# A change to a kernel

A Trainium2 kernel in raw Bass. Each change is traced through the code before it is run; then its result is given, and at the end why.

## The inputs

From the reference program:

~~~python
D_MODEL = 1024
BATCH = 1
SEQ = 256
DEPTH = 2
N_MEM = 256
HEAD_DIM = 64
N_MEM_HEADS = 4
MEM_WIDTH = N_MEM_HEADS * HEAD_DIM
CONV_WIDTH = D_MODEL - MEM_WIDTH
CONV_K = 3
N_Q_HEADS = CONV_WIDTH // HEAD_DIM
N_KV_HEADS = 4
GROUP = N_Q_HEADS // N_KV_HEADS
Q_WIDTH = N_Q_HEADS * HEAD_DIM
KV_WIDTH = N_KV_HEADS * HEAD_DIM
A_PROJ = 3 * CONV_WIDTH + MEM_WIDTH
B_PROJ = Q_WIDTH + MEM_WIDTH
WINDOW = 128
BLOCK = 128
REL_BUCKETS = 32
REL_MAX_DIST = 128
D_FF = ((8 * D_MODEL + 3 * 256 - 1) // (3 * 256)) * 256
N_A = DEPTH // 2
N_B = DEPTH - N_A
EPS = 1e-5
N_MIXERS = 2
N_ML_LAYERS = (DEPTH + 1) // 2
N_NSA_LAYERS = DEPTH // 2
RMS_EPS = 1e-6
LN_EPS = 1e-6
NEG_INF = -1e30
ML_INNER = 2 * D_MODEL
ML_HEADS = 4
ML_DH = ML_INNER // ML_HEADS
ML_CONV = 4
ML_QKV_BLK = 4
ML_NBLK = ML_INNER // ML_QKV_BLK
ML_CHUNK = 64
NSA_HEADS = 16
NSA_GROUPS = 4
NSA_HPG = NSA_HEADS // NSA_GROUPS
NSA_DK = 64
NSA_DV = 64
NSA_INNER = NSA_HEADS * NSA_DV
ROPE_DIM = NSA_DK // 4
def setup_inputs(seed=0):
    out = dict(first_inputs(seed))
    for name, value in second_inputs(seed + 1).items():
        if name != "x":
            out[name + "_2"] = value
    return out
def setup_inputs(seed=0):
    import zlib
    import numpy as np
    out = dict(_drawn_inputs(seed))
    spreads = {}
    factors = {'kv_norm': 3.934,
     'b_sinks': 6.75,
     'mem_norm': 7.967,
     'ml_conv_b_2': 3.077,
     'ml_ln_w_2': 5.395,
     'ml_skip_2': 8.0,
     'nsa_norm_2': 8.0,
     'nsa_b_gate_2': 8.0,
     'nsa_cmp_pe_2': 4.659,
     'final_norm_2': 2.957}
    for name, (base, spread) in spreads.items():
        noise = np.random.default_rng([zlib.crc32(name.encode()), seed]).standard_normal(out[name].shape)
        drawn = base * np.exp(spread * noise) if base else spread * noise
        out[name] = __import__('jax').numpy.asarray(drawn.astype(out[name].dtype))
    for name, factor in factors.items():
        out[name] = (out[name] * factor).astype(out[name].dtype)
    return out
~~~

## The kernel

This version passes the check below. Parts that the changes do not touch are left out, as marked.

~~~python
from contextlib import ExitStack
import numpy as np
import concourse.bass as bass
from concourse import mybir
F32 = mybir.dt.float32
F32R = mybir.dt.float32r
ALU = mybir.AluOpType
ACT = mybir.ActivationFunctionType
AX_X = mybir.AxisListType.X
P = 128
T = 256
D = 1024
KC = D // P
HD = 64
CONV_CH = 6
DFF = 2816
FC = DFF // P
EPS1 = 1e-5
EPS2 = 1e-6
NEG = -1e30
SCALE = HD ** -0.5
ML_HEADS = 4
ML_CH = 16
ML_SCALE = 512 ** -0.5
NCMP = 15
RING = 6
RAW = 3
AHEAD = 4
COLS = {}
_at = 0
for _name, _n in (("mem_norm", 8), ("mix0", 8), ("ffn0", 8), ("kv", 8), ("mix1", 8), ("ffn1", 8), ("final1", 8),
                  ("ml", 8), ("nsa", 8), ("final2", 8), ("aconv", 18), ("mlconv", 64), ("mlconvb", 16), ("lnw", 16),
                  ("skip", 16), ("sinks", 12), ("bif", 1), ("bgate", 48), ("pe", 64), ("cmpmask", 30), ("cmpany", 2)):
    COLS[_name] = (_at, _at + _n)
    _at += _n
NCOLS = _at
class Chunk:
    def __init__(self, u, n, bank, free):
        self.u, self.n, self.bank, self.free = u, n, bank, free
_units = 0
_chunks = []
def _plan(entries, banks):
    global _units
    out = {}
    for i, e in enumerate(entries):
        if e[0] == "out":
            out[e] = _units
            _units += 1
            continue
        bank = banks[len(out) % len(banks)] if isinstance(banks, list) else banks(e)
        last = [c.n for c in _chunks if c.bank == bank]
        c = Chunk(_units, len(_chunks), bank, last[-1] + 1 if last else 0)
        _chunks.append(c)
        out[e] = c
        _units += 2 if e[0] in ("V", "vs", "vw") else 1
    return out
def _trip(j):
    return [("u", j), ("b", j), ("c", j)]
A_PRE = [("qm", 0), ("qm", 1)] + _trip(0) + [("K", 0, 0), ("K", 0, 1), ("V", 0)]
A_FILL = [_trip(1), [("K", 1, 0), ("K", 1, 1)], _trip(2), [("V", 1)], _trip(3), _trip(4), _trip(5)]
B_PRE = [("K", 0), ("K", 1), ("V", 0), ("q", 0), ("q", 1)]
B_FILL = [[("q", i // 2 + 2)] if i % 2 == 0 else [] for i in range(12)]
N_PRE = [("kc", 0), ("kc", 1), ("vc", 0), ("vc", 1), ("ks", 0), ("ks", 1), ("kw", 0), ("kw", 1), ("vs",), ("vw",),
         ("q", 0), ("q", 1)]
N_FILL = [[e] for e in (("q", 2), ("z", 0), ("q", 3), ("z", 1), ("q", 4), ("z", 2), ("q", 5), ("z", 3), ("q", 6),
                        ("z", 4), ("q", 7), ("z", 5), ("z", 6), ("z", 7))]
FFN_ORDER = [("g", 0), ("up", 0)] + [e for k in range(FC) for e in (
    [("g", k + 1), ("up", k + 1)] if k + 1 < FC else []) + [("out", k)]]
OUT_ORDER = [("out", k) for k in range(KC)]
def _flat(fill):
    return [e for f in fill for e in f]
def _ffn_bank(e):
    return 4 + 2 * (e[1] % 2) + (e[0] == "up")
PA = _plan(A_PRE + _flat(A_FILL), [1, 3, 5, 7])
PA_OUT = _plan(OUT_ORDER, [])
PF0 = _plan(FFN_ORDER, _ffn_bank)
PB = _plan(B_PRE + _flat(B_FILL), [1, 3, 5, 7])
PB_OUT = _plan(OUT_ORDER, [])
PF1 = _plan(FFN_ORDER, _ffn_bank)
PM = _plan([("x", c) for c in range(ML_CH)], [4, 5, 6])
PM.update(_plan([("z", c) for c in range(ML_CH)], lambda e: 5 + e[1] if e[1] < 2 else (5, 3)[e[1] % 2]))
PM_OUT = _plan([("out", c) for c in range(ML_CH)], [])
PN = _plan(N_PRE, [5, 6, 7])
PN.update(_plan(_flat(N_FILL), [7]))
PN_OUT = _plan(OUT_ORDER, [])
UNITS = _units
TASKS = ([("mem", 0, i) for i in range(4)] + [("swa", 0, i) for i in range(12)]
         + [("mem", 1, i) for i in range(4)] + [("nsa", 0, i) for i in range(16)])
MEM_A, SWA, MEM_B, NSA = (0, 4), (4, 16), (16, 20), (20, 36)
DRAIN = 4
Y_A_SLOTS = [0, 1, 2, 3, 4, 6, 5, 7]
Y_FFN0 = 8
Y_B = Y_FFN0 + FC
Y_FFN1 = Y_B + 8
Y_ML = Y_FFN1 + FC
Y_N = Y_ML + ML_CH
Y_OF_PAIR = [Y_A_SLOTS.index(6), Y_A_SLOTS.index(7)] + [Y_B + i for i in range(8)] + [Y_N + i for i in range(8)]
S_FFN0, S_FFN1, S_ML = 0, FC, 2 * FC
M_FFN0 = CONV_CH
M_FFN1 = M_FFN0 + FC
M_ML = M_FFN1 + FC
M_N = M_ML + ML_CH
def swa_head(i):
    c, par = i // 2, i % 2
    return 3 * (2 * (c // 3) + par) + c % 3
def nsa_head(i):
    c, par = i // 2, i % 2
    return 4 * (2 * (c // 4) + par) + c % 4
def build(nc, xT, memT, stream, cols_d, ident_d, causal_d, bias_d, swamask_d, rope_d, perm_d, sel_d, bd_d, wif_d,
          gatew_d, w1_d, w2_d, out):
    with ExitStack() as ctx:
        def sem(name):
            return ctx.enter_context(nc.semaphore(name))
        base = (nc.sbuf_base + 63) // 64 * 64
        room = nc.sbuf_usable_end - base
        top = [0]
        def region(nbytes):
            at = top[0]
            top[0] += (nbytes + 31) // 32 * 32
            assert top[0] <= room, (top[0], room)
            return at
        def place(name, at, shape, dt=F32):
            return nc.alloc_sbuf_tensor_at(name, shape, dt, offset=base + at)
        def own(name, shape, dt=F32):
            n = int(np.prod(shape[1:])) * 4
            return place(name, region(n), shape, dt)
        raw = own("raw", [P, RAW, 1024])
        wh = own("wh", [P, RING, 1024], F32R)
        wl = own("wl", [P, RING, 1024], F32R)
        x = own("x", [P, KC, T])
        hxa = own("hxa", [P, KC, 2, T], F32R)
        xsq_at = region(8192)
        xsq = place("xsq", xsq_at, [P, KC, T])
        wif = place("wif", xsq_at, [P, 48, 36])
        R = own("R", [P, T])
        Rm = own("Rm", [P, T])
        std = own("std", [P, T])
        cols = own("cols", [P, NCOLS])
        ident = own("ident", [P, P])
        ones = own("ones", [P, P])
        causal = own("causal", [P, P])
        rope = own("rope", [P, 2, T])
        perm = own("perm", [P, P])
        sel4 = own("sel4", [4, 4, P])
        w2 = own("w2", [P, 2, HD])
        eps = own("eps", [P, 3])
        rcol = own("rcol", [P, 2])
        nmax = own("nmax", [P, 2, 6])
        sums = own("sums", [P, 2, 6])
        coef = own("coef", [P, 2, 6])
        esink = own("esink", [P, 2, 2])
        gates = own("gates", [P, 2, 48])
        gcol = own("gcol", [P, 2, 4])
        vbar = own("vbar", [P, 2])
        gwh = own("gwh", [P, KC, 48], F32R)
        gwl = own("gwl", [P, KC, 48], F32R)
        A = region(16384)
        B = region(16384)
        C = region(17792)
        Dr = region(16384)
        E = region(16384)
        F = region(12 * 384 * 4)
        y = place("y", A, [P, 8, 2, T], F32R)
        hxb = place("hxb", C, [P, KC, 2, T], F32R)
        mem = place("mem", Dr + 8192, [P, KC, T])
        hxm = place("hxm", B, [P, KC, 2, T], F32R)
        gatew = place("gatew", E + 13824, [P, KC, 48])
        qm = place("qm", Dr, [P, 8, T])
        mk = place("mk", E, [P, 2, 2, T])
        mv = place("mv", E + 4096, [P, 2, 2, T])
# ... lines 171 to 229 left out
        ps = ctx.enter_context(nc.psum_tensor("ps", [P, 8, 512], F32))
        def col(name, i=0, n=1, rows=slice(0, P)):
            a = COLS[name][0] + i
            return cols[rows, a:a + n]
# ... lines 234 to 268 left out
        def z_of(c):
            return zlo[:, c, :] if c < 8 else zhi[:, c - 8, :]
        NEEDS = {}
# ... lines 272 to 279 left out
            def __init__(self, eng, s):
                self.eng, self.sem, self.n, self.loop = eng, s, 0, 0
            def __call__(self, ins):
                ins.then_inc(self.sem, 1)
                self.n += 1
                self.eng.wait_ge(self.sem, self.n + self.loop)
# ... lines 286 to 292 left out
            def load(u, s):
                sp.wait_ge(wl_ready, u - RAW + 1)
                sp.dma_start(raw[:, s % RAW, :], stream[u]).then_inc(landed[s % RAW], 16)
            sp.dma_start(mem[:], memT).then_inc(mem_landed, 16)
            for u in range(RAW, RING):
                load(u, u)
            for dst, src in ((ident[:], ident_d), (causal[:], causal_d), (rope[:], rope_d), (perm[:], perm_d),
                             (sel4[:], sel_d), (w2[:], w2_d), (gatew[:], gatew_d)):
                sp.dma_start(dst, src).then_inc(consts_landed, 16)
            sp.dma_start(biasm[:], bias_d).then_inc(bias_landed, 16)
            sp.dma_start(swamask[:], swamask_d).then_inc(bias_landed, 16)
            with sp.Fori(1, UNITS // RING) as i:
                for s in range(RING):
                    load(RING * i + s, s)
            for u in range(UNITS // RING * RING, UNITS):
                load(u, u)
            sp.wait_ge(x_ready, 32)
            sp.dma_start(out, x[:]).then_inc(out_stored, 16)
            sp.wait_ge(out_stored, 16)
        @block.tensor
        def _(pe):
            def weights(u):
                pe.wait_ge(wl_ready, u + 1)
            def three(o, w_s, w_cols, act, hi, lo, start, stop=False):
                pe.matmul(o, wh[:, w_s, w_cols], act[hi], start=start, stop=False, skip_group_check=True)
                pe.matmul(o, wh[:, w_s, w_cols], act[lo], start=False, stop=False, skip_group_check=True)
                return pe.matmul(o, wl[:, w_s, w_cols], act[hi], start=False, stop=stop, skip_group_check=True)
            def project_to(u, s, bank, free, hx, first=None):
                if free is not None:
                    pe.wait_ge(proj_taken, free)
                weights(u)
                for k in range(KC):
                    if first is not None:
                        pe.wait_ge(lo_ready, first + k + 1)
                    mm = three(ps[:, bank, 0:T], s % RING, slice(k * P, k * P + P), hx,
                               (slice(None), k, 0), (slice(None), k, 1), start=(k == 0), stop=(k == KC - 1))
                mm.then_inc(unit_done, 1)
            def project(c, hx, first=None):
                project_to(c.u, c.u, c.bank, c.free or None, hx, first)
            def project_tokens(c, hx):
                if c.free:
                    pe.wait_ge(proj_taken, c.free)
                for half in range(2):
                    weights(c.u + half)
                    s = (c.u + half) % RING
                    for kk in range(4):
                        k = 4 * half + kk
                        wc = slice(kk * 256, kk * 256 + 256)
                        for st in range(2):
                            o = ps[:, c.bank, st * T:st * T + T]
                            tok = slice(st * P, st * P + P)
                            pe.matmul(o, hx[:, k, 0, tok], wh[:, s, wc], start=(k == 0 and st == 0), stop=False,
                                      skip_group_check=True)
                            pe.matmul(o, hx[:, k, 1, tok], wh[:, s, wc], start=False, stop=False,
                                      skip_group_check=True)
                            mm = pe.matmul(o, hx[:, k, 0, tok], wl[:, s, wc], start=False, stop=(k == KC - 1),
                                           skip_group_check=True)
                    mm.then_inc(unit_done, 1)
            def accumulate(u, s, yk, first, last):
                weights(u)
                for n in range(KC):
                    mm = three(ps[:, n // 2, n % 2 * T:n % 2 * T + T], s % RING, slice(n * P, n * P + P), y,
                               (slice(None), yk, 0), (slice(None), yk, 1), start=(first and n % 2 == 0), stop=last)
                    if last and n % 2 == 1 and n < KC - 1:
                        mm.then_inc(acc_done, 1)
                mm.then_inc(unit_done, 1)
            def sumsq(bank, n):
                for k in range(KC):
                    if k % 2 == 0:
                        pe.wait_ge(sq_ready, 4 * n + k // 2 + 1)
                    mm = pe.matmul(ps[:, bank, 0:T], ones[:], xsq[:, k, :], start=(k == 0), stop=(k == KC - 1))
                mm.then_inc(sumsq_ready, 1)
            def turn_r(r, norm, bank):
                pe.wait_ge(rms_ready, norm + 1)
                for st in range(2):
                    mm = pe.transpose(ps[:, bank, st:st + 1], r[0:1, st * P:st * P + P], ident[0:1, 0:1])
                mm.then_inc(rrow_turned, 1)
            def attend(a, b, plan, fills, hx):
                for i in range(a, b + DRAIN):
                    if i < b:
                        scores(i)
                    if i - a < len(fills):
                        fill(i - a, plan, fills, hx)
                    if a <= i - 2 < b:
                        turn(i - 2)
                    if a <= i - 3 < b:
                        head(i - 3)
            def fill(i, plan, fills, hx):
                for e in fills[i]:
                    if plan is PN and i >= 1 and fills[i - 1][0][0] == "q":
                        pe.wait_ge(q_roped, 5 + fills[i - 1][0][1])
                    if e[0] == "V":
                        project_tokens(plan[e], hxm)
                    else:
                        project(plan[e], hxm if e[0] == "K" else hx)
                    if plan is PN and e[0] == "q":
                        rope_turn(4 + e[1], 7, T)
            def scores(t):
                kind, layer, i = TASKS[t]
                c, par = i // 2, i % 2
                rows = slice(HD * par, HD * par + HD)
                if t >= 2:
                    pe.wait_ge(exp_ready, t - 1)
                pe.wait_ge(proj_taken, NEEDS[kind, layer, c])
                sa = ps[:, 2 * (t % 2), :]
                sb = ps[:, 2 * (t % 2) + 1, :]
                if kind == "mem":
                    qc = (6 + c) if layer == 1 else c
                    for st in range(2):
                        mm = pe.matmul(sa[:, st * T:st * T + T], qm[rows, qc, st * P:st * P + P],
                                       mk[rows, layer, c, :], start=True, stop=True)
                elif kind == "swa":
                    for st in range(2):
                        mm = pe.matmul(sa[:, st * P:st * P + P + st * P], qm[rows, c, st * P:st * P + P],
                                       kb[rows, c // 3, 0:P + st * P], start=True, stop=True)
                else:
                    pe.wait_ge(q_roped, 5 + c)
                    kc = c // 4
                    for st in range(2):
                        tok = slice(st * P, st * P + P)
                        o = slice(st * P, st * P + P + st * P)
                        pe.matmul(sa[:, o], nqr[rows, c, tok], ks[rows, kc, 0:P + st * P], start=True, stop=True)
                        pe.matmul(sb[:, o], nqr[rows, c, tok], kw[rows, kc, 0:P + st * P], start=True, stop=True)
                        mm = pe.matmul(sa[:, 384 + NCMP * st:384 + NCMP * st + NCMP], nq[rows, c, tok],
                                       kcmp[rows, kc, :], start=True, stop=True)
                mm.then_inc(scores_ready, 1)
            def turn(t):
                kind, layer, i = TASKS[t]
                pe.wait_ge(probs_ready, t + 1)
                if t >= 1:
                    pe.wait_ge(pT_copied, t)
                    if TASKS[t - 1][0] == "nsa":
                        pe.wait_ge(pT2_copied, t - NSA[0])
                pr = prob[:, t % 3, :]
                if kind == "mem":
                    for st in range(2):
                        for mt in range(2):
                            mm = pe.transpose(ps[:, 4, mt * T + st * P:mt * T + st * P + P],
                                              pr[:, st * T + mt * P:st * T + mt * P + P], ident[:])
                else:
                    for b in range(2 if kind == "nsa" else 1):
                        for k in range(3):
                            mm = pe.transpose(ps[:, 4 + b, k * P:k * P + P],
                                              pr[:, b * 416 + k * P:b * 416 + k * P + P], ident[:])
                    if kind == "nsa":
                        for st in range(2):
                            mm = pe.transpose(ps[0:NCMP, 4 + st, 384:512],
                                              pr[:, 384 + NCMP * st:384 + NCMP * st + NCMP], ident[:])
                mm.then_inc(turned, 1)
            def head(t):
                kind, layer, i = TASKS[t]
                c, par = i // 2, i % 2
                pe.wait_ge(pT_copied, t + 1)
                pair = t // 2
                if par == 0 and kind == "nsa" and c >= 1:
                    pe.wait_ge(prod_ready, M_N + c)
                elif par == 0 and pair >= 1:
                    pe.wait_ge(y_ready, Y_OF_PAIR[pair - 1] + 1)
                rows = slice(HD * par, HD * par + HD)
                o = ps[rows, 6, 0:T]
                o1 = ps[rows, 6, P:T]
                pt = pT[:, t % 2, :]
                if kind == "mem":
                    if layer == 0:
                        pe.wait_ge(proj_taken, PA["V", 0].n + 1)
                    h = i
                    for mt in range(2):
                        mm = pe.matmul(o, mv[:, layer, mt, h * HD:h * HD + HD], pt[:, mt * T:mt * T + T],
                                       start=(mt == 0), stop=(mt == 1))
                elif kind == "swa":
                    g = 2 * (c // 3) + par
                    pe.matmul(o, vb[:, 0, g * HD:g * HD + HD], pt[:, 0:T], start=True, stop=False)
                    mm = pe.matmul(o1, vb[:, 1, g * HD:g * HD + HD], pt[:, T:T + P], start=False, stop=True)
                else:
                    pe.wait_ge(pT2_copied, t - NSA[0] + 1)
                    g = 2 * (c // 4) + par
                    gc = slice(g * HD, g * HD + HD)
                    pe.matmul(o, vs[:, 0, gc], pt[:, 0:T], start=True, stop=False)
                    pe.matmul(o1, vs[:, 1, gc], pt[:, T:T + P], start=False, stop=False)
                    pe.matmul(o, vw[:, 0, gc], pt[:, 512:512 + T], start=False, stop=False)
                    pe.matmul(o1, vw[:, 1, gc], pt[:, 512 + T:896], start=False, stop=False)
                    cmp_p = pt[0:NCMP, :].rearrange("p (s c) -> p s c", s=2)[:, :, 384:512]
                    mm = pe.matmul(o, vcmp[:, g, :], cmp_p, start=False, stop=True)
                mm.then_inc(head_out, 1)
            def out_project(plan, y0, slots):
                for k in range(KC):
                    pe.wait_ge(y_ready, y0 + k + 1)
                    accumulate(plan["out", k], plan["out", k], slots[k], k == 0, k == KC - 1)
# ... lines 481 to 516 left out
            pe.wait_ge(proj_taken, PF0["g", 0].n)
            out_project(PA_OUT, 0, Y_A_SLOTS)
            ffn(PF0, 2, Y_FFN0, 2)
            project(PB["K", 0], hxb, 24)
# ... lines 521 to 525 left out
            project(PB["q", 1], hxa)
            attend(SWA[0], MEM_B[1], PB, B_FILL, hxa)
            pe.wait_ge(proj_taken, PF1["g", 0].n)
            out_project(PB_OUT, Y_B, range(KC))
            ffn(PF1, 4, Y_FFN1, 5)
            sumsq(0, 5)
            def qkv(c):
                pe.wait_ge(xconv_ready, c + 1)
                if c >= 2:
                    pe.wait_ge(qk_copied, c - 1)
                pe.matmul(ps[:, c % 2, 0:T], bdqk[:, 0, c, :], xconv[:, c, :], start=True, stop=True)
                pe.matmul(ps[:, c % 2, T:2 * T], bdqk[:, 1, c, :], xconv[:, c, :], start=True, stop=True)\
                    .then_inc(qk_ready, 1)
                if c >= 1:
                    pe.wait_ge(vT_copied, c)
                pe.matmul(ps[:, 2, 0:T], bdv[:, c, :], xpad[:, c % 2, 3:T + 3], start=True, stop=True)\
                    .then_inc(vT_ready, 1)
# ... lines 543 to 607 left out
            def ml_var(h):
                pe.wait_ge(m_den, h + 1)
                pe.wait_ge(m_sq, h + 1)
                for c in range(4):
                    mm = pe.matmul(ps[:, 4, T:2 * T], ones[:], h_sq[:, c, :], start=(c == 0), stop=(c == 3))
                mm.then_inc(m_var, 1)
            def gate_chunks(a, b):
                for c in range(a, min(b, ML_CH)):
                    project(PM["z", c], hxa)
# ... lines 617 to 629 left out
            def rope_turn(r, bank, at):
                e = (("ks", 0), ("ks", 1), ("kw", 0), ("kw", 1))[r] if r < 4 else ("q", r - 4)
                pe.wait_ge(proj_taken, PN[e].n + 1)
                if 2 <= r < 6:
                    pe.wait_ge(q_roped, r - 1)
                src = (ks[:, 0, :], ks[:, 1, :], kw[:, 0, :], kw[:, 1, :])[r] if r < 4 else nq[:, r - 4, :]
                pe.matmul(ps[:, bank, at:at + T], perm[:], src, start=True, stop=True).then_inc(q_turned, 1)
            def compress(kv, t0, t1):
                if t0 == 0:
                    pe.wait_ge(blk_ready, kv + 1)
                for t in range(t0, t1):
                    mm = pe.matmul(ps[:, 1 + kv, 0:4 * NCMP], w1[:, kv, t, :],
                                   blk[:, kv, t, :, :].rearrange("p g c -> p (g c)"), start=(t == 0), stop=(t == 15))
                if t1 == 16:
                    mm.then_inc(h1_sum, 1)
# ... lines 645 to 654 left out
                    else:
                        mm = pe.matmul(ps[0:NCMP, 4, HD + g * HD:2 * HD + g * HD], h1g, w2[:, 1, :],
                                       start=True, stop=True)
                mm.then_inc(cmp_sum, 1)
            for j, e in enumerate(N_PRE):
                if e[0] in ("vs", "vw"):
                    project_tokens(PN[e], hxa)
                else:
                    project(PN[e], hxa, 56 if j == 0 else None)
                if j == 1:
                    sumsq(0, 7)
                if j == 2:
                    turn_r(R, 7, 4)
                    pe.wait_ge(w1_landed, 16)
                if 4 <= j < 8:
                    compress(0, 4 * (j - 4), 4 * (j - 3))
                if 8 <= j:
                    compress(1, 4 * (j - 8), 4 * (j - 7))
                if 5 <= j <= 8:
                    rope_turn(j - 5, 3 * ((j - 5) % 2), 0)
                if j == 9:
                    pe.wait_ge(gw_ready, 1)
                    pe.wait_ge(proj_taken, PN["vs",].n + 1)
                    for st in range(2):
                        tok = slice(st * P, st * P + P)
                        for k in range(KC):
                            o = ps[:, 4, 64 + st * 48:64 + st * 48 + 48]
                            pe.matmul(o, hxa[:, k, 0, tok], gwh[:, k, :], start=(k == 0), stop=False)
                            pe.matmul(o, hxa[:, k, 1, tok], gwh[:, k, :], start=False, stop=False)
                            mm = pe.matmul(o, hxa[:, k, 0, tok], gwl[:, k, :], start=False, stop=(k == KC - 1))
                    mm.then_inc(glog_done, 1)
                if j == 11:
                    rope_turn(4, 0, 0)
                    pe.wait_ge(glog_ready, 1)
                    compress_out(0)
            rope_turn(5, 3, 0)
            compress_out(1)
            pe.wait_ge(cmp_ready, 2)
            pe.wait_ge(q_roped, 6)
            attend(*NSA, PN, N_FILL, hxa)
            out_project(PN_OUT, Y_N, range(KC))
            sumsq(0, 8)
        @block.scalar
        def _(act):
            link = Chain(act, act_chain)
            def split(v):
                if v >= RING:
                    act.wait_ge(unit_done, v - RING + 1)
                act.wait_ge(landed[v % RAW], 16 * (v // RAW + 1))
                act.activation(wh[:, v % RING, :], raw[:, v % RAW, :], ACT.Copy).then_inc(wh_ready, 1)
            def ahead(u):
                if u + AHEAD < UNITS:
                    split(u + AHEAD)
            def ahead_in_loop(i, s):
                v = s + AHEAD
                act.wait_ge(unit_done, RING * i + (v - RING + 1))
                act.wait_ge(landed[v % RAW], 32 * i + 16 * (v // RAW + 1))
                act.activation(wh[:, v % RING, :], raw[:, v % RAW, :], ACT.Copy).then_inc(wh_ready, 1)
            def ahead_of(c, e):
                ahead(c.u)
                if e[0] in ("V", "vs", "vw"):
                    ahead(c.u + 1)
            def squares(src, rnd=None):
                for p in range(4):
                    if rnd is not None:
                        act.wait_ge(x_ready, 4 * rnd + p + 1)
                    act.activation(xsq[:, 2 * p:2 * p + 2, :], src[:, 2 * p:2 * p + 2, :], ACT.Square)\
                        .then_inc(sq_ready, 1)
            def highs(src, hx, gain, rnd=None):
                for k in range(KC):
                    if rnd is not None and k % 2 == 0:
                        act.wait_ge(x_ready, 4 * rnd + k // 2 + 1)
                    act.activation(hx[:, k, 0, :], src[:, k, :], ACT.Copy, scale=col(gain, k)).then_inc(hi_ready, 1)
            def root(norm, e, bank=0):
                act.wait_ge(sumsq_ready, norm + 1)
                act.activation(std[:], ps[:, bank, 0:T], ACT.Sqrt, bias=eps[:, e:e + 1], scale=1.0 / D)\
                    .then_inc(std_ready, 1)
            def attend(a, b, plan, fills):
                for i in range(a, b + DRAIN):
                    if i < b:
                        exps(i)
                    if i - a < len(fills):
                        for e in fills[i - a]:
                            ahead_of(plan[e], e)
                            if e[0] == "c":
                                high(t_y[:], e[1], e[1])
                            if e[0] == "z":
                                act.wait_ge(proj_taken, plan[e].n + 1)
                                act.activation(n_e[:, e[1] % 2, :], zs[:, e[1], :], ACT.Exp, scale=-1.0)\
                                    .then_inc(z_exp, 1)
                    if a <= i - 2 < b:
                        copy_turned(i - 2)
                    if i - DRAIN >= a and (i - DRAIN) % 2 == 1:
                        head_high(i - DRAIN)
            def exps(t):
                kind, layer, i = TASKS[t]
                act.wait_ge(rowmax_ready, t + 1)
                if t >= 3:
                    act.wait_ge(turned, t - 2)
                b = t % 2
                sa = ps[:, 2 * b, :]
                sb = ps[:, 2 * b + 1, :]
                def one(dst, src, j):
                    return act.activation(prob[:, t % 3, dst], src, ACT.Exp, bias=nmax[:, b, j:j + 1],
                                          accum_out=sums[:, b, j:j + 1])
                for st in range(2):
                    if kind == "mem":
                        e = one(slice(st * T, st * T + T), sa[:, st * T:st * T + T], st)
                        continue
                    o = slice(st * P, st * P + P + st * P)
                    if kind == "swa":
                        one(o, sa[:, o], st)
                        e = act.activation(esink[:, b, st:st + 1], nmax[:, b, st:st + 1], ACT.Exp,
                                           bias=col("sinks", swa_head(i)))
                    else:
                        c = slice(384 + NCMP * st, 384 + NCMP * st + NCMP)
                        one(c, sa[:, c], st)
                        one(o, sa[:, o], 2 + st)
                        e = one(slice(416 + o.start, 416 + o.stop), sb[:, o], 4 + st)
                e.then_inc(exp_ready, 1)
            def copy_turned(t):
                kind, layer, i = TASKS[t]
                act.wait_ge(turned, t + 1)
                if t >= 2:
                    act.wait_ge(head_out, t - 1)
                n = 2 * T if kind == "mem" else 384
                if kind == "nsa":
                    act.activation(pT[0:NCMP, t % 2, 384:512], ps[0:NCMP, 4, 384:512], ACT.Copy)
                act.activation(pT[:, t % 2, 0:n], ps[:, 4, 0:n], ACT.Copy).then_inc(pT_copied, 1)
            def head_high(t):
                kind, layer, i = TASKS[t]
                c = i // 2 + (6 if kind == "mem" else 0)
                if kind == "nsa":
                    act.wait_ge(prod_ready, M_N + c + 1)
                    act.activation(y[:, c, 0, :], n_y[:], ACT.Copy).then_inc(yhi_ready, 1)
                else:
                    act.wait_ge(head_out, t + 1)
                    act.activation(y[:, c, 0, :], ps[:, 6, 0:T], ACT.Copy).then_inc(yhi_ready, 1)
            def silu(n):
                act.wait_ge(proj_taken, n + 1)
                act.activation(f_s[:], f_g[:], ACT.Silu).then_inc(silu_ready, 1)
            def high(src, slot, m):
                act.wait_ge(prod_ready, m + 1)
                act.activation(y[:, slot, 0, :], src, ACT.Copy).then_inc(yhi_ready, 1)
            def ffn(plan, norm, m0, rnd, gain):
                u0, n0 = plan["g", 0].u, plan["g", 0].n
                highs(x, hxa, gain, rnd)
                squares(x, rnd)
                ahead(u0)
                root(norm, 0)
                silu(n0)
                ahead(u0 + 1)
                high(f_h[:], 0, m0)
                ahead(u0 + 2)
                silu(n0 + 2)
                ahead(u0 + 3)
                high(f_h[:], 1, m0 + 1)
                ahead(u0 + 4)
                shift, s0 = divmod(u0 + 5, RING)
                with act.Fori(shift, shift + (FC - 2) // 2) as i:
                    for j in range(2):
                        ahead_in_loop(i, s0 + 3 * j)
                        silu(4 * i + (n0 + 4 + 2 * j - 4 * shift))
                        ahead_in_loop(i, s0 + 3 * j + 1)
                        high(f_h[:], j, 2 * i + (m0 + 2 + j - 2 * shift))
                        ahead_in_loop(i, s0 + 3 * j + 2)
                ahead(u0 + 3 * FC - 1)
            act.wait_ge(x_landed, 16)
            act.wait_ge(cols_landed, 16)
            highs(x, hxa, "mix0")
            for v in range(3):
                split(v)
            squares(x)
# ... lines 828 to 850 left out
            for e in B_PRE[2:]:
                ahead_of(PB[e], e)
            attend(SWA[0], MEM_B[1], PB, B_FILL)
            for k in range(KC):
                ahead(PB_OUT["out", k])
# ... lines 856 to 883 left out
            def decays(h):
                act.wait_ge(m_e, h + 1)
                act.activation(h_em[:, h % 2, :], ps[:, 2, T:2 * T], ACT.Copy).then_inc(m_em, 1)
                act.activation(h_w[:, h % 2, 0:384], h_w[:, h % 2, 0:384], ACT.Exp).then_inc(m_w, 1)
            def gate_chunks(a, b):
                for c in range(a, min(b, ML_CH)):
                    ahead(PM["z", c].u)
# ... lines 891 to 904 left out
            def gate_silu(c):
                act.wait_ge(proj_taken, PM["z", ML_CH - 1].n + 1)
                if c >= 2:
                    act.wait_ge(prod_ready, M_ML + c - 1)
                act.activation(z_s[:, c % 2, :], z_of(c), ACT.Silu).then_inc(silu_ready, 1)
# ... lines 910 to 921 left out
                if j in (8, 11):
                    kv = int(j == 11)
                    act.wait_ge(h1_sum, kv + 1)
                    act.activation(h1[:, kv, :], ps[:, 1 + kv, 0:4 * NCMP], ACT.Silu).then_inc(h1_ready, 1)
                if j == 10:
                    act.wait_ge(glog_ready, 1)
                    act.activation(gates[:], gates[:], ACT.Exp, scale=-1.0).then_inc(gexp_ready, 1)
            attend(*NSA, PN, N_FILL)
            for k in range(KC):
                ahead(PN_OUT["out", k])
            squares(x, 6)
            root(8, 1)
        @block.vector
        def _(dve):
            link = Chain(dve, dve_chain)
            def low(s, wait):
                dve.wait_ge(wh_ready, wait)
                dve.tensor_tensor(wl[:, s % RING, :], raw[:, s % RAW, :], wh[:, s % RING, :].bitcast(F32),
                                  ALU.subtract).then_inc(wl_ready, 1)
            def ahead(u):
                if u + AHEAD < UNITS:
                    low(u + AHEAD, u + AHEAD + 1)
            def ahead_in_loop(i, s):
                low(s + AHEAD, RING * i + (s + AHEAD + 1))
            def lows(src, hx, gain, stage, ks_=range(KC)):
                for k in ks_:
                    dve.wait_ge(hi_ready, 8 * stage + k + 1)
                    dve.scalar_tensor_tensor(out=hx[:, k, 1, :], in0=src[:, k, :], scalar=col(gain, k),
                                             in1=hx[:, k, 0, :].bitcast(F32), op0=ALU.mult, op1=ALU.subtract)\
                        .then_inc(lo_ready, 1)
            def invert(norm, dst):
                dve.wait_ge(std_ready, norm + 1)
                dve.reciprocal(dst[:], std[:]).then_inc(rms_ready, 1)
                dve.wait_ge(rms_ready, norm + 1)
            def take_from(u, bank, dst, r, scale=None):
                dve.wait_ge(unit_done, u + 1)
                src = ps[:, bank, 0:T]
                if scale is None:
                    dve.tensor_tensor(dst, src, r[:], ALU.mult).then_inc(proj_taken, 1)
                else:
                    dve.scalar_tensor_tensor(out=dst, in0=src, scalar=scale, in1=r[:], op0=ALU.mult,
                                             op1=ALU.mult).then_inc(proj_taken, 1)
            def take(c, dst, r, scale=None):
                ahead(c.u)
                take_from(c.u, c.bank, dst, r, scale)
            def take_tokens(c, dst):
                ahead(c.u)
                ahead(c.u + 1)
                dve.wait_ge(unit_done, c.u + 2)
                for st in range(2):
                    mm = dve.tensor_scalar(dst[:, st, :], ps[:, c.bank, st * T:st * T + T], rcol[:, st:st + 1],
                                           None, ALU.mult)
                mm.then_inc(proj_taken, 1)
            def take_rcol(n, bank):
                dve.wait_ge(rrow_turned, n + 1)
                link(dve.tensor_copy(rcol[:], ps[:, bank, 0:2]))
            def residual(rnd, u_last, after=None):
                for p in range(4):
                    if p < 3:
                        dve.wait_ge(acc_done, 3 * rnd + p + 1)
                    else:
                        dve.wait_ge(unit_done, u_last + 1)
                    dve.tensor_tensor(x[:, 2 * p:2 * p + 2, :], x[:, 2 * p:2 * p + 2, :], ps[:, p, :], ALU.add)\
                        .then_inc(x_ready, 1)
                    if after is not None and p:
                        after(p - 1)
                if after is not None:
                    after(3)
            def low_part(src, slot, yi):
                dve.wait_ge(yhi_ready, yi + 1)
                dve.tensor_tensor(y[:, slot, 1, :], src, y[:, slot, 0, :].bitcast(F32), ALU.subtract)\
                    .then_inc(y_ready, 1)
            def attend(a, b, fill):
                for i in range(a, b + DRAIN):
                    if i - 3 >= a and i - 3 < b and TASKS[a][0] == "nsa":
                        copy_window(i - 3)
                    done = i - DRAIN if i - DRAIN >= a and (i - DRAIN) % 2 == 1 else None
                    if done is not None and TASKS[a][0] == "nsa":
                        gate_pair(done)
                    if i < b:
                        rowmax(i)
                    if a <= i - 1 < b:
                        normalise(i - 1)
                    fill(i - a)
                    if done is not None:
                        head_low(done)
            def rowmax(t):
                kind, layer, i = TASKS[t]
                b = t % 2
                dve.wait_ge(scores_ready, t + 1)
                nm = nmax[:, b, :]
                if kind == "mem":
                    dve.tensor_reduce(nm[:, 0:2], ps[:, 2 * b, :].rearrange("p (s m) -> p s m", s=2), AX_X, ALU.max,
                                      negate=True).then_inc(rowmax_ready, 1)
                elif kind == "swa":
                    h = swa_head(i)
                    sa = ps[:, 2 * b, 0:384]
                    link(dve.tensor_tensor(sa, sa, biasm[:, h, :], ALU.add))
                    dve.tensor_reduce(nm[:, 0:1], sa[:, 0:P], AX_X, ALU.max)
                    link(dve.tensor_reduce(nm[:, 1:2], sa[:, P:384], AX_X, ALU.max))
                    dve.tensor_scalar(nm[:, 0:2], nm[:, 0:2], col("sinks", h), -1.0, ALU.max, ALU.mult)\
                        .then_inc(rowmax_ready, 1)
                else:
                    both = ps[:, 2 * b:2 * b + 2, :]
                    diag = both.rearrange("p a (i c) -> p a i c", c=T)[:, :, :, 0:P]
                    dve.tensor_tensor(diag, diag, causal[:].unsqueeze(1).unsqueeze(1).to_broadcast([P, 2, 2, P]),
                                      ALU.add)
                    cm = ps[:, 2 * b, 384:384 + 2 * NCMP]
                    link(dve.tensor_tensor(cm, cm, col("cmpmask", 0, 2 * NCMP), ALU.add))
                    branches = nm[:, 2:6].rearrange("p (a s) -> p a s", s=2)
                    dve.tensor_reduce(branches[:, :, 0], both[:, :, 0:P], AX_X, ALU.max, negate=True)
                    dve.tensor_reduce(nm[:, 0:2], cm.rearrange("p (s c) -> p s c", s=2), AX_X, ALU.max, negate=True)
                    dve.tensor_reduce(branches[:, :, 1], both[:, :, P:384], AX_X, ALU.max, negate=True)\
                        .then_inc(rowmax_ready, 1)
            def normalise(t):
                kind, layer, i = TASKS[t]
                b = t % 2
                dve.wait_ge(exp_ready, t + 1)
                n = 6 if kind == "nsa" else 2
                if kind == "swa":
                    link(dve.tensor_tensor(sums[:, b, 0:2], sums[:, b, 0:2], esink[:, b, :], ALU.add))
                link(dve.reciprocal(coef[:, b, 0:n], sums[:, b, 0:n]))
                if kind == "nsa":
                    h = nsa_head(i)
                    cf = coef[:, b, :].rearrange("p (r s) -> p r s", s=2)
                    link(dve.tensor_tensor(cf, cf, gates[:, :, 3 * h:3 * h + 3].rearrange("p s r -> p r s"),
                                           ALU.mult))
                parts = ([(0, T), (T, 2 * T)] if kind == "mem" else [(0, P), (P, 384)] if kind == "swa" else
                         [(384, 399), (399, 414), (0, P), (P, 384), (416, 416 + P), (416 + P, 800)])
                for j, (lo, hi) in enumerate(parts):
                    pr = prob[:, t % 3, lo:hi]
                    mm = dve.tensor_scalar(pr, pr, coef[:, b, j:j + 1], None, ALU.mult)
                mm.then_inc(probs_ready, 1)
            def copy_window(t):
                dve.wait_ge(turned, t + 1)
                if t - NSA[0] >= 2:
                    dve.wait_ge(head_out, t - 1)
                dve.tensor_copy(pT[0:NCMP, t % 2, 896:1024], ps[0:NCMP, 5, 384:512])
                dve.tensor_copy(pT[:, t % 2, 512:896], ps[:, 5, 0:384]).then_inc(pT2_copied, 1)
            def gate_pair(t):
                c = TASKS[t][2] // 2
                dve.wait_ge(head_out, t + 1)
                dve.wait_ge(z_silu, c + 1)
                dve.tensor_tensor(n_y[:], ps[:, 6, 0:T], zs[:, c, :], ALU.mult).then_inc(prod_ready, 1)
            def head_low(t):
                kind, layer, i = TASKS[t]
                c = i // 2 + (6 if kind == "mem" else 0)
                low_part(n_y[:] if kind == "nsa" else ps[:, 6, 0:T], c, Y_OF_PAIR[t // 2])
            def ffn(plan, norm, si0, y0, rnd, u_last, gain, stage):
                residual(rnd, u_last, lambda p: lows(x, hxa, gain, stage, (2 * p, 2 * p + 1)))
                u0 = plan["g", 0].u
                def gate(u, par):
                    take_from(u, 4 + 2 * par, f_g[:], R)
                def up(u, n, par, si, yi):
                    take_from(u, 5 + 2 * par, f_u[:], R)
                    dve.wait_ge(proj_taken, n + 1)
                    dve.wait_ge(silu_ready, si + 1)
                    dve.tensor_tensor(f_h[:], f_s[:], f_u[:], ALU.mult).then_inc(prod_ready, 1)
                    low_part(f_h[:], par, yi)
                ahead(u0)
                invert(norm, R)
                gate(u0, 0)
                ahead(u0 + 1)
                up(u0 + 1, plan["up", 0].n, 0, si0, y0)
                ahead(u0 + 2)
# ... lines 1087 to 1112 left out
            def take_a(e):
# ... lines 1114 to 1132 left out
                dve.tensor_tensor(t_y[:], t_y[:], t_b[:], ALU.mult).then_inc(prod_ready, 1)
                low_part(t_y[:], j, Y_A_SLOTS.index(j))
            for j, e in enumerate(A_PRE):
                if e == ("K", 0, 0):
# ... lines 1137 to 1148 left out
            def fill_a(i):
                for e in (A_FILL[i] if i < len(A_FILL) else []):
                    take_a(e)
# ... lines 1152 to 1167 left out
            def fill_b(i):
                for e in (B_FILL[i] if i < len(B_FILL) else []):
                    take(PB[e], qm[:, e[1], :], R, scale=SCALE)
            attend(SWA[0], MEM_B[1], fill_b)
# ... lines 1172 to 1175 left out
            def norm_x(gain, after=None):
                for k in range(KC):
                    e = dve.scalar_tensor_tensor(out=x[:, k, :], in0=x[:, k, :], scalar=col(gain, k), in1=R[:],
                                                 op0=ALU.mult, op1=ALU.mult)
                    if k % 2 == 1:
                        e.then_inc(x_ready, 1)
# ... lines 1182 to 1213 left out
            def centre(h):
                v = mvt[:, :, 512 * h:512 * h + 512]
                link(dve.tensor_reduce(vbar[:], v, AX_X, ALU.add))
                link(dve.tensor_scalar(vbar[:], vbar[:], -1.0 / 512, None, ALU.mult))
                for st in range(2):
                    e = dve.tensor_scalar(v[:, st, :], v[:, st, :], vbar[:, st:st + 1], None, ALU.add)
                e.then_inc(v_centred, 1)
# ... lines 1221 to 1240 left out
            def decays(h):
                dve.wait_ge(mB, h + 1)
                w = h_w[:, h % 2, :]
                dve.tensor_scalar(w[:, 0:T], ps[:, 2, 0:T], gcol[:, 0, h:h + 1], 0.0, ALU.add, ALU.min)
                dve.tensor_scalar(w[:, T:T + P], ps[:, 2, P:T], gcol[:, 1, h:h + 1], 0.0, ALU.add, ALU.min)\
                    .then_inc(m_e, 1)
            def weigh(h):
                dve.wait_ge(m_mask, h + 1)
                dve.wait_ge(mS, h + 1)
                dve.scalar_tensor_tensor(out=h_s[:, h % 2, :], in0=ps[:, h % 2, 0:384], scalar=ML_SCALE,
                                         in1=h_w[:, h % 2, 0:384], op0=ALU.mult, op1=ALU.mult).then_inc(m_s, 1)
            def gate_chunks(a, b):
                for c in range(a, min(b, ML_CH)):
                    take(PM["z", c], z_of(c), R)
# ... lines 1255 to 1302 left out
            def rotate(r, bank, at):
                src = (ks[:, 0, :], ks[:, 1, :], kw[:, 0, :], kw[:, 1, :])[r] if r < 4 else nq[:, r - 4, :]
                dst = src if r < 4 else nqr[:, r - 4, :]
                dve.wait_ge(q_turned, r + 1)
                dve.tensor_tensor(rt[:], ps[:, bank, at:at + T], rope[:, 1, :], ALU.mult)
                link(dve.tensor_tensor(dst, src, rope[:, 0, :], ALU.mult))
                dve.tensor_tensor(dst, dst, rt[:], ALU.add).then_inc(q_roped, 1)
                dve.wait_ge(q_roped, r + 1)
            def blocks(kv, kc):
                view = kraw[:, kc, :].rearrange("p (b a q) -> p a b q", a=8, q=2)
                for par in range(2):
                    rows = slice(HD * par, HD * par + HD)
                    pos = col("pe", 32 * kv, 32, rows).rearrange("p (a q) -> p a q", q=2)
                    for q in range(2):
                        for th in range(2):
                            e = dve.tensor_tensor(
                                blk[HD * q:HD * q + HD, kv, 8 * th:8 * th + 8, 2 * kc + par, :],
                                view[rows, :, th:th + NCMP, q],
                                pos[:, 8 * th:8 * th + 8, q].unsqueeze(2).to_broadcast([HD, 8, NCMP]), ALU.add)
                return e
# ... lines 1323 to 1363 left out
            def fill_n(i):
                if 2 <= i + 1 and i >= 1 and i - 1 < len(N_FILL) and N_FILL[i - 1][0][0] == "z":
                    c = N_FILL[i - 1][0][1]
                    dve.wait_ge(z_den, c + 1)
                    dve.reciprocal(n_e[:, c % 2, :], n_e[:, c % 2, :]).then_inc(z_inv, 1)
                for e in (N_FILL[i] if i < len(N_FILL) else []):
                    if e[0] == "q":
                        take(PN[e], nq[:, e[1], :], R, scale=SCALE)
                        rotate(4 + e[1], 7, T)
                    else:
                        take(PN[e], zs[:, e[1], :], R)
# ... lines 1375 to 1403 left out
def stream_units(a):
    units = []
    def chunk(w, lo_or_cols):
        cols = np.arange(lo_or_cols, lo_or_cols + P) if np.isscalar(lo_or_cols) else lo_or_cols
        units.append(w[:, cols].reshape(KC, P, P).transpose(1, 0, 2).reshape(P, 1024))
    def tokens(w, lo):
        v = w[:, lo:lo + 256].reshape(2, 4, P, 256).transpose(0, 2, 1, 3).reshape(2, P, 1024)
        units.extend([v[0], v[1]])
    def rows(w, idx):
        units.append(w[idx])
    def ffn(i):
        g, u, d = a["w_gate"][i], a["w_up"][i], a["w_down"][i]
        chunk(g, 0)
        chunk(u, 0)
        for k in range(FC):
            if k + 1 < FC:
                chunk(g, (k + 1) * P)
                chunk(u, (k + 1) * P)
            rows(d, slice(k * P, k * P + P))
    def head_cols(heads):
        return np.concatenate([np.arange(h * HD, h * HD + HD) for h in heads])
    w = a["a_w_in"][0]
    for e in A_PRE + _flat(A_FILL):
# ... lines 1427 to 1430 left out
        else:
            chunk(w, {"u": 0, "b": 768, "c": 1536, "qm": 2304}[e[0]] + e[1] * P)
    for k in Y_A_SLOTS:
        rows(a["a_w_out"][0], slice(k * P, k * P + P))
    ffn(0)
# ... lines 1436 to 1470 left out
    def put(name, v):
        lo, hi = COLS[name]
        cols[:, lo:hi] = v
    def col(v):
        return np.asarray(v).reshape(-1, P).T
# ... lines 1476 to 1542 left out
def kernel(**inputs):
# ... lines 1544 to 1548 left out
    args = [nc.dram_tensor(k, v.shape, mybir.dt.from_np(v.dtype), kind="ExternalInput").ap()
            for k, v in arrays.items()]
    out = nc.dram_tensor("out_dram", (P, KC, T), F32, kind="ExternalOutput").ap()
# ... lines 1552 to 1556 left out
~~~

## The check

Each version is built for the chip and then run in the instruction-level simulator with its race detector on. The run must end, and the outputs must be finite and agree with the reference within bounds. A version can fail by a data race, a semaphore race, a deadlock, NaN or inf, wrong values, a read of memory that it has not written, or a refusal by the build. The simulator fills memory that was never written with NaN and refuses most reads of bytes that still belong to an earlier tile.

## Change 1, to the kernel above

~~~diff
--- before.py
+++ after.py
@@ -59,7 +59,7 @@
 A_PRE = [("qm", 0), ("qm", 1)] + _trip(0) + [("K", 0, 0), ("K", 0, 1), ("V", 0)]
 A_FILL = [_trip(1), [("K", 1, 0), ("K", 1, 1)], _trip(2), [("V", 1)], _trip(3), _trip(4), _trip(5)]
 B_PRE = [("K", 0), ("K", 1), ("V", 0), ("q", 0), ("q", 1)]
-B_FILL = [[("q", i // 2 + 2)] if i % 2 == 0 else [] for i in range(12)]
+B_FILL = [[("q", i // 2 + 2)] if i % 2 == 1 else [] for i in range(12)]
 N_PRE = [("kc", 0), ("kc", 1), ("vc", 0), ("vc", 1), ("ks", 0), ("ks", 1), ("kw", 0), ("kw", 1), ("vs",), ("vw",),
          ("q", 0), ("q", 1)]
 N_FILL = [[e] for e in (("q", 2), ("z", 0), ("q", 3), ("z", 1), ("q", 4), ("z", 2), ("q", 5), ("z", 3), ("q", 6),
@@ -371,10 +371,10 @@
                 for i in range(a, b + DRAIN):
                     if i < b:
                         scores(i)
+                    if a <= i - 2 < b:
+                        turn(i - 2)
                     if i - a < len(fills):
                         fill(i - a, plan, fills, hx)
-                    if a <= i - 2 < b:
-                        turn(i - 2)
                     if a <= i - 3 < b:
                         head(i - 3)
             def fill(i, plan, fills, hx):
@@ -731,6 +731,10 @@
                     .then_inc(std_ready, 1)
             def attend(a, b, plan, fills):
                 for i in range(a, b + DRAIN):
+                    if a <= i - 3 < b:
+                        copy_turned(i - 3)
+                    if i - DRAIN >= a and (i - DRAIN) % 2 == 1:
+                        head_high(i - DRAIN)
                     if i < b:
                         exps(i)
                     if i - a < len(fills):
@@ -742,10 +746,6 @@
                                 act.wait_ge(proj_taken, plan[e].n + 1)
                                 act.activation(n_e[:, e[1] % 2, :], zs[:, e[1], :], ACT.Exp, scale=-1.0)\
                                     .then_inc(z_exp, 1)
-                    if a <= i - 2 < b:
-                        copy_turned(i - 2)
-                    if i - DRAIN >= a and (i - DRAIN) % 2 == 1:
-                        head_high(i - DRAIN)
             def exps(t):
                 kind, layer, i = TASKS[t]
                 act.wait_ge(rowmax_ready, t + 1)
@@ -998,13 +998,13 @@
                     done = i - DRAIN if i - DRAIN >= a and (i - DRAIN) % 2 == 1 else None
                     if done is not None and TASKS[a][0] == "nsa":
                         gate_pair(done)
+                    if done is not None:
+                        head_low(done)
+                    if a <= i - 1 < b:
+                        normalise(i - 1)
                     if i < b:
                         rowmax(i)
-                    if a <= i - 1 < b:
-                        normalise(i - 1)
                     fill(i - a)
-                    if done is not None:
-                        head_low(done)
             def rowmax(t):
                 kind, layer, i = TASKS[t]
                 b = t % 2
~~~

### Trace

1. The hunks in order.
   - `B_FILL`: q chunks 2..7 move from even to odd fill trips (`qm`, `proj_taken`, banks 1, 3, 5, 7).
   - PE `attend`: `turn(i - 2)` moves before `fill` (bank 4, `turned`, `pT_copied`).
   - ACT `attend`: the copy becomes `copy_turned(i - 3)`, and it and `head_high(i - DRAIN)` move to the top (`pT`, `y`, bank 6, `pT_copied`, `yhi_ready`).
   - The old ACT lines at the bottom are removed.
   - DVE `attend`: `head_low` and `normalise(i - 1)` move before `rowmax(i)` and `fill` (`y`, `y_ready`, `prob`, `nmax`).

2. Does the new `B_FILL` break a supply? q2 is now filled at trip 1 and first used by scores at trip 4 (c = 2). q7 is filled at trip 11 and used by the mem task with `qc = 7` at trip 14. `_flat(B_FILL)` keeps its order, so unit numbers, banks and the stream stay the same. All three engines index the same list, so this closes.

3. Can PE's `turn` and ACT's later copy block each other? At PE trip i, `turn(i-2)` waits `pT_copied` >= i-2, which `copy_turned(i-3)` supplies at the top of ACT trip i. That copy waits `turned` >= i-2, given by `turn(i-3)` in PE trip i-1. Reaching ACT trip i needs `exps(i-1)`, whose `rowmax` needs only `scores(i-1)`. `head(i-3)` waits `pT_copied` >= i-2, the same copy. With a=0, b=4 the last copy, t=3, falls at i=6, inside the loop to 7. No cycle here.

4. Does `normalise` before `rowmax` harm `nmax` or `prob`? `normalise(i-1)` waits `exp_ready` >= i, which `exps(i-1)` supplies in ACT trip i-1 after `rowmax(i-1)` in DVE trip i-1. `rowmax(i)` rewrites `nmax` slot i%2, last read by `exps(i-2)`. The exp wait covers that read. This one closes.

5. Does moving the head work before the fill change the order of `yhi_ready`? That semaphore is a plain count, and `low_part` waits `yhi_ready, yi + 1` with fixed positions: `Y_A_SLOTS = [0, 1, 2, 3, 4, 6, 5, 7]`. Slot 6, the first mem pair, is position 5, so `Y_OF_PAIR[0]` = 5. Slot 4, of trip 4, is position 4.

6. Layer A by hand, a=0, b=4, i=0..7. `A_FILL` trips are: 0 trip 1, 1 K, 2 trip 2, 3 V, 4 trip 3, 5 trip 4, 6 trip 5. Slot 0 belongs to `A_PRE`. After i=4, slots 0, 1, 2, 3 have been made: `yhi_ready` = 4 and `prod_ready` = 4. Head work appears when `(i - DRAIN) % 2 == 1`, so at i=5 with t=1 and at i=7 with t=3.

7. Trip 5 on ACT now: `copy_turned(2)`, then `head_high(1)`, which waits `head_out` >= 2 (`head(1)`, PE trip 4) and raises `yhi_ready` to 5. No `exps` follows, since 5 < 4 is false. Then the fill's c entry runs `high(t_y[:], 4, 4)`, which waits `prod_ready` >= 5.

8. Trip 5 on DVE now: `head_low(1)` comes first. It calls `low_part(ps[:, 6, 0:T], 6, 5)` and waits `yhi_ready` >= 6. Only 5 exist. The sixth is the increment of `high` for slot 4 on ACT.

9. Who raises `prod_ready` to 5? The line `dve.tensor_tensor(t_y[:], t_y[:], t_b[:], ALU.mult).then_inc(prod_ready, 1)` in `take_a`, reached through `fill(5)`. On DVE that now stands behind `head_low(1)`. So DVE waits for ACT's high of slot 4, and ACT waits for DVE's product of slot 4.

10. Could another increment break the cycle? Slots 5 and 7 come later on ACT, behind the same blocked wait. FFN increments start at `M_FFN0 = CONV_CH` = 6, after this attention. Part of `take_a` is left out, but its product and low lines are printed. The older order ran trip 4's fill before the head work on both engines, matching position 4 before position 5.

11. The remaining phases: in SWA no fill makes `y` slots, and in NSA the highs follow pair order only, so the count stays aligned there. Those phases lie behind the stop.

12. Forecast: the first failure should be at trip 5 of the first mem attention. DVE waits for `yhi_ready` 6 and ACT for `prod_ready` 5, each increment sitting behind the other's wait in its own queue. This holds on every schedule, and no earlier race was found in the printed lines. A deadlock is expected.

Verdict before the run: it deadlocks (chance of passing: 3 in 100).

### Result

The version deadlocked.

~~~text
DeadlockException: Deadlock detected!
simulate(): machine quiescent with 18 timeline(s) still parked — deadlock:
  core 0 I-6074: parked on SemWait { wait: SyncWait { sync_type: semaphore, id: 125, ant_name: Some("prod_ready"), wait_mode: sem_ge_imm, wait_value: Some(5), wait_reg: None }, receive_overhead_ns: 8 }
  core 0 I-7586: parked on SemWait { wait: SyncWait { sync_type: semaphore, id: 126, ant_name: Some("yhi_ready"), wait_mode: sem_ge_imm, wait_value: Some(6), wait_reg: None }, receive_overhead_ns: 7 }
  core 0 I-9580: parked on SemWait { wait: SyncWait { sync_type: semaphore, id: 115, ant_name: Some("x_ready"), wait_mode: sem_ge_imm, wait_value: Some(16), wait_reg: None }, receive_overhead_ns: 8 }
[cut]
~~~

## Trying a fix

Steps 7 to 9 found this: the parked `prod_ready` 5 is ACT's, the parked `yhi_ready` 6 is DVE's; the rest is cut. `Y_A_SLOTS` must number slot 6 before slot 4. That one table also orders `out_project` and the stream, and keeps the early head work.

~~~diff
--- before.py
+++ after.py
@@ -89,5 +89,5 @@
 MEM_A, SWA, MEM_B, NSA = (0, 4), (4, 16), (16, 20), (20, 36)
 DRAIN = 4
-Y_A_SLOTS = [0, 1, 2, 3, 4, 6, 5, 7]
+Y_A_SLOTS = [0, 1, 2, 3, 6, 4, 5, 7]
 Y_FFN0 = 8
 Y_B = Y_FFN0 + FC
~~~

Slot 6 takes position 4, so `head_low(1)` waits for `yhi_ready` 5, which `head_high(1)` gives before ACT waits for slot 4's product. Slots 4, 5 and 7 then match 6, 7 and 8. `Y_OF_PAIR`, `out_project` and the streamed rows follow the table; only the order of the sum changes. The later phases number their pairs in order, and no new cycle shows there. A left-out use of the old order, or a fault hidden by the deadlock, remains the risk. Chance of passing: 88 in 100.

The patched version passed the check.

The run confirms that the renumbering ends the deadlock with every reordering kept; the patched version was not run on a chip. It cures the fault: one table changes, no wait is added, and no part of the change is given up. The output projection adds slot 6 before slot 4, and the outputs stay within the bounds. No hunk was run alone, so none is proven by itself, and no other printed place needs the same repair. The message did print one more parked wait, on `x_ready` 16; the printed increments of `x_ready` are all DVE's, in later work behind its parked wait.

## Why change 1 failed

A counting semaphore does not say which increment raised it, so a fixed wait position has to count the increment that it stands for, and no increment whose producer stands behind the wait. The code shows it: `low_part` waits for `yi + 1`, and in layer A its callers take that position from `Y_A_SLOTS`.

Before the change the slot list was safe because ACT and DVE both ran trip 5's fill before the head work, as the list did.

A chip should hang too (not run): the Trainium skill's page on debugging hangs lists unsatisfiable semaphore waits as a cause.

The trace in hindsight. The forecast was right, and steps 6 to 9 decided it. Step 9 leaned on `take_a`, partly left out, but its product and low lines are printed; step 2 relied on `NEEDS`, whose filling is left out. Step 3 was too narrow in saying that `rowmax` needs only `scores(i-1)`: in DVE's queue it now also stands behind `normalise(i-2)` and, in the longer phases, `head_low`; this closes no cycle with the copy. In the simulator the pass of the patched version bears out, for the reorderings together, the closures of steps 2 to 4 on the q fills, the later copy and the earlier `normalise`, and step 11 on the later phases.

To carry over. When work that increments a shared counting semaphore is moved across other work that increments it, recount each fixed wait position against the new order of increments, and check whether the producer of the missing increment stands behind that wait.
